# A change to a kernel

A Trainium2 kernel in raw Bass. Each change is traced through the code before it is run; then its result is given, and at the end why.

## The inputs

From the reference program:

~~~python
D_MODEL = 2048
BATCH = 1
SEQ = 256
DEPTH = 1
DEC_BATCH = 1
DEC_SEQ = 32
PAST_LEN = 256
CHUNK = 64
Q_BLOCK = 128
MIX_WIDTH = D_MODEL
W_ATTN = MIX_WIDTH // 2
W_SSM = MIX_WIDTH - W_ATTN
HEAD_DIM = 128
N_HEADS = W_ATTN // HEAD_DIM
SSM_GROUP = 16
N_SSM_GROUPS = W_SSM // SSM_GROUP
SSM_STATE = 64
N_EXPERT_GROUPS = 4
EXPERTS_PER_GROUP = 8
N_EXPERTS = N_EXPERT_GROUPS * EXPERTS_PER_GROUP
TOP_K = 2
D_EXPERT = D_MODEL // 4
MOE_BLOCK = 128
PLE_DIM = 256
ALPHA = (2 * DEPTH) ** 0.25
BETA = (8 * DEPTH) ** -0.25
LN_EPS = 1e-5
kernel_name = 'hymba_sb_s5_hmoe_stream_step'
~~~

The reference program's inputs, by name, type and shape:

~~~text
x_prompt: float32 [1, 256, 2048]
x_sample: float32 [1, 32, 2048]
p_prompt: float32 [1, 1, 256, 256]
p_sample: float32 [1, 1, 32, 256]
cache_k: float32 [1, 1, 256, 8, 128]
cache_v: float32 [1, 1, 256, 8, 128]
state_ssm_re: float32 [1, 1, 64, 64]
state_ssm_im: float32 [1, 1, 64, 64]
ln_in_g: float32 [2048]
ln_in_b: float32 [2048]
w_in: float32 [1, 2048, 4096]
ssm_lam_re: float32 [1, 64, 64]
ssm_lam_im: float32 [1, 64, 64]
ssm_log_step: float32 [1, 64]
ssm_b_re: float32 [1, 64, 64, 16]
ssm_b_im: float32 [1, 64, 64, 16]
ssm_c_re: float32 [1, 64, 16, 64]
ssm_c_im: float32 [1, 64, 16, 64]
ssm_d: float32 [1, 64, 16]
ssm_w_glu: float32 [1, 1024, 1024]
ssm_b_glu: float32 [1, 1024]
g_attn: float32 [1, 1024]
g_ssm: float32 [1, 1024]
w_out: float32 [1, 2048, 2048]
ln1_g: float32 [1, 2048]
ln1_b: float32 [1, 2048]
w_router_group: float32 [1, 2048, 4]
b_router_group: float32 [1, 4]
w_router_expert: float32 [1, 2048, 32]
b_router_expert: float32 [1, 32]
w_exp_gate: float32 [1, 32, 2048, 512]
w_exp_up: float32 [1, 32, 2048, 512]
w_exp_down: float32 [1, 32, 512, 2048]
w_ple_gate: float32 [1, 2048, 2048]
w_ple_proj: float32 [1, 256, 2048]
ln2_g: float32 [1, 2048]
ln2_b: float32 [1, 2048]
~~~

## The kernel

This version passes the check below. Parts that the changes do not touch are left out, as marked.

~~~python
import math
from contextlib import ExitStack
import concourse.bass as bass
from concourse import mybir
P = 128
POOL_PER_PAIR = 84
DVE_PER_CHUNK = 47
F32 = mybir.dt.float32
I32 = mybir.dt.int32
ALU = mybir.AluOpType
ACT = mybir.ActivationFunctionType
AX_X = mybir.AxisListType.X
ds = bass.ds
class OwnOrder:
    def __init__(self, eng, sem):
        self.eng, self.sem, self.base, self.n = eng, sem, 0, 0
    def __call__(self, ins):
        self.n += 1
        return ins.then_inc(self.sem, 1)
    def wait(self):
        self.eng.wait_ge(self.sem, self.base + self.n)
    def enter(self, base):
        self.base, self.n = base, 0
def build(nc, x_prompt, x_sample, p_prompt, p_sample, cache_k, cache_v, state_ssm_re, state_ssm_im,
# ... lines 25 to 30 left out
    _, TP, D = x_prompt.shape
    TS = x_sample.shape[1]
    T = TP + TS
    KC = D // P
    NH, DH = cache_k.shape[3], cache_k.shape[4]
    PAST = cache_k.shape[2]
    W = NH * DH
    NCH = W // P
    NG, NS = ssm_lam_re.shape[1:]
    GC = ssm_d.shape[2]
    NJ = NG * NS // P
    JC = NJ // NCH
    NE, _, FE = w_exp_gate.shape[1:]
    NGRP = w_router_group.shape[2]
    EPG = NE // NGRP
    FC = FE // P
    PLC = w_ple_proj.shape[1] // P
    LN_EPS = 1e-5
    ALPHA = 2.0 ** 0.25
    SCALE = float(DH) ** -0.5
    NEG = -1e30
    TT = [(0, P), (P, P), (2 * P, TS)]
    NT = len(TT)
    assert (TP, TS, PAST, DH, JC, P // NS) == (256, 32, 256, P, 4, 2)
    B = 64
    MB = -(-T // B)
    NOV = T * 2 // B
    assert NOV % 3 == 0 and NE % 4 == 0
    XROWS = 2 * T + B
    YROWS = (NE + NOV) * B
    RW = NGRP + NE
# ... lines 62 to 84 left out
    xs_dram = nc.dram_tensor("rows_by_expert", (XROWS, D), F32, kind="Internal").ap()
    ys_dram = nc.dram_tensor("expert_rows_out", (YROWS, D), F32, kind="Internal").ap()
# ... lines 87 to 95 left out
    with ExitStack() as ctx:
        def sb(name, shape, dt=F32):
            return ctx.enter_context(nc.sbuf_tensor(name, shape, dt))
        def sem(name):
            return ctx.enter_context(nc.semaphore(name))
        bank = ctx.enter_context(nc.psum_tensor("bank", [P, 8, 512], F32))
        xT = sb("xT", [P, KC, T])
        accT = xT
        hT = sb("hT", [P, KC, T])
        mergedT = hT
        w_ring = sb("w_ring", [P, 4, D])
        NEW = 3 * FE * D // (P * D)
        e_ring = sb("e_ring", [P, NEW, D])
        rows = sb("rows", [P, NT, D])
# ... lines 110 to 116 left out
        ident = sb("ident", [P, P])
# ... lines 118 to 122 left out
        pT = sb("pT", [P, PLC, T])
        ple_sig = sb("ple_sig", [P, T])
        ple_tmp = sb("ple_tmp", [P, T])
        w_router = sb("w_router", [P, KC, RW])
        b_router = sb("b_router", [P, RW])
# ... lines 128 to 133 left out
        gate1 = sb("gate1", [P, NT])
        gate2 = sb("gate2", [P, NT])
        NTAB = NE + NOV + 2
        FULL = NTAB + NOV + 1
        tab_f = sb("tab_f", [1, FULL + NE + 2])
        tab = sb("tab", [1, FULL + NE + 2], I32)
        flag = sb("flag", [1, 2])
# ... lines 141 to 143 left out
        def carve(flat, shape, cursor):
            n = int(math.prod(shape))
            v = flat[:, cursor[0]:cursor[0] + n]
            cursor[0] += n
            assert cursor[0] <= flat.shape[1], cursor
            if len(shape) == 1:
                return v
            names = "abcde"[:len(shape)]
            return v.rearrange(f"p ({' '.join(names)}) -> p {' '.join(names)}",
                               **{names[i]: shape[i] for i in range(1, len(shape))})
        def early(*shape):
            return carve(e_flat, shape, used)
# ... lines 156 to 183 left out
        ZW = P + TP + PAST + TS
# ... lines 185 to 205 left out
        route_at, rank_at, place_at = [0], [0], [0]
        def route(*shape):
            return carve(xT_exp[:].rearrange("p k h n -> p (k h n)"), shape, route_at)
        logits = route(NT, RW)
# ... lines 210 to 226 left out
        place = carve(sig_flat, (NT, NE), place_at)
        picked = carve(sig_flat, (NT, NE), place_at)
        sums = sb("sums", [P, 4, NT])
        ov = (ple_sig[0:1, 0:NOV * NE], ple_tmp[0:1, 0:NOV * NE], route(NOV * NE)[0:1])
        sums_ov = sb("sums_ov", [1, NOV])
        in_use = sb("in_use", [1, NOV])
        t_used = [0]
# ... lines 234 to 251 left out
        dve_own = sem("dve_own")
# ... lines 253 to 273 left out
        w_landed = [sem(f"w_landed{s}") for s in range(4)]
        dense_done = sem("dense_done")
# ... lines 276 to 328 left out
        xh_ready = sem("xh_ready")
        gb1_landed = sem("gb1_landed")
        hg_ready = sem("hg_ready")
        h_rows_ready = sem("h_rows_ready")
        hT_ready = sem("hT_ready")
        hT_copied = sem("hT_copied")
        logits_ready = sem("logits_ready")
# ... lines 336 to 339 left out
        idx_ready = sem("idx_ready")
# ... lines 341 to 356 left out
        plg_sig = sem("plg_sig")
        ple_mul = sem("ple_mul")
        ple_done = sem("ple_done")
        all_stored = sem("all_stored")
        gb2_landed = sem("gb2_landed")
# ... lines 362 to 372 left out
        N_GLU = 4 * NCH
        N_OUT = N_GLU + NCH
        N_PLE = N_OUT + KC
        PAD_STORES = 16 * (1 + NOV // 3 + NE // 4)
        LAST_C = NCH
        def further_blocks(eng, body):
            count = eng.value_load(tab[0:1, NTAB + NOV:NTAB + NOV + 1], min_val=0, max_val=NOV)
            with eng.Fori(0, NOV) as i:
                with eng.If(count > i):
                    body(i)
            return count
        def table(eng, own, c, cb, tp1, tp2):
            w = tb[:, cb]
            own(eng.tensor_tensor(w[:, :, :, 0], par[:, 1:3, ds(c * JC, JC)],
                                  ones[:, 0:2 * JC].rearrange("p (r j) -> p r j", r=2), ALU.mult))
            own.wait()
            k = 1
            while k < TP:
                s4 = [P, 2, JC, k]
                own(eng.tensor_tensor(tp1[:, :, :, 0:k], w[:, :, :, 0:k],
                                      w[:, 0:1, :, k - 1:k].to_broadcast(s4), ALU.mult))
                own(eng.tensor_tensor(tp2[:, :, :, 0:k], w[:, :, :, 0:k],
                                      w[:, 1:2, :, k - 1:k].to_broadcast(s4), ALU.mult))
                own.wait()
                own(eng.tensor_tensor(w[:, 0, :, k:2 * k], tp1[:, 0, :, 0:k], tp2[:, 1, :, 0:k], ALU.subtract))
                own(eng.tensor_tensor(w[:, 1, :, k:2 * k], tp1[:, 1, :, 0:k], tp2[:, 0, :, 0:k], ALU.add))
                own.wait()
                k *= 2
            return eng.tensor_tensor(w[:, :, :, TP:T], w[:, :, :, 0:TS],
                                     ones[:, 0:1].unsqueeze(1).unsqueeze(1).to_broadcast([P, 2, JC, TS]), ALU.mult)
        @block.sync
        def _(sp):
            def x_load(t):
                sp.dma_start(rows[0:TT[t][1], t, :], x_src[t]).then_inc(x_landed[t], 16)
            x_load(0)
            for f, src in enumerate(rows_v):
# ... lines 409 to 416 left out
            def settled():
                sp.wait_ge(x_landed[0], 16)
            def w_load(slot, wait, src, width=P):
                if wait is not None:
                    sp.wait_ge(dense_done, wait)
                    settled()
                sp.dma_start(w_ring[:, slot, 0:src.shape[1] * width].rearrange("p (k n) -> p k n", n=width),
                             src).then_inc(w_landed[slot], 16)
# ... lines 425 to 444 left out
            sp.dma_start(b_router[:, 0:NGRP], b_router_group[0].partition_broadcast(P)).then_inc(router_landed, 16)
            sp.dma_start(b_router[:, NGRP:RW], b_router_expert[0].partition_broadcast(P)).then_inc(router_landed, 16)
            with sp.Fori(1, NCH) as c:
                chunk(c, False)
# ... lines 449 to 452 left out
            def expert_piece(b, e, s, first):
                if not first:
                    sp.wait_ge(ew_used, b * NEW + (s + 1 - NEW))
                    settled()
                if s < 8:
                    src = (wg_v, wu_v)[s % 2][:, ds(e, 1), 4 * (s // 2):4 * (s // 2) + 4, :]
                    dst = e_ring[:, s, :].rearrange("p (a k f) -> p a k f", a=1, k=4)
                else:
                    src = wd_v[:, ds(e, 1), s - 8, :]
                    dst = e_ring[:, s:s + 1, :]
                sp.dma_start(dst, src).then_inc(ew_landed[s], 16)
            def expert_load(b, e):
                for s in range(NEW):
                    expert_piece(b, e, s, False)
            sp.wait_ge(merged_s, NCH)
            sp.wait_ge(last_stored, 64)
            sp.wait_ge(pt_copied, PLC)
            for m in range(4, KC):
                w_load(m % 4, N_OUT + m - 3, w_out_v[:, :, m * P:(m + 1) * P])
                expert_piece(0, 0, m - 4, True)
            sp.wait_ge(dense_done, N_PLE)
            sp.dma_start(w_ring[:, 2, :], ln1_g[0].partition_broadcast(P)).then_inc(gb1_landed, 16)
            sp.dma_start(w_ring[:, 3, :], ln1_b[0].partition_broadcast(P)).then_inc(gb1_landed, 16)
            def ple_load(i, wait):
                sp.wait_ge(dense_done, wait)
                settled()
                sp.dma_start(w_ring[:, 0, :].rearrange("p (k n) -> p k n", n=P), w_plg_v[:, :, ds(i * P, P)]).then_inc(w_landed[0], 16)
                sp.dma_start(w_ring[:, 1, 0:PLC * P].rearrange("p (k n) -> p k n", n=P), w_plp_v[:, :, ds(i * P, P)]).then_inc(w_landed[1], 16)
            ple_load(0, N_PLE)
            expert_load(1, 1)
            sp.wait_ge(h_rows_ready, NT)
            sp.dma_start(w_ring[:, 2, :], ln2_g[0].partition_broadcast(P)).then_inc(gb2_landed, 16)
            sp.dma_start(w_ring[:, 3, :], ln2_b[0].partition_broadcast(P)).then_inc(gb2_landed, 16)
            with sp.Fori(1, NE // 2) as i:
                ple_load(i, i * 2 + N_PLE)
                expert_load(i * 2, i * 2)
                expert_load(i * 2 + 1, i * 2 + 1)
            sp.wait_ge(tab_ready, 1)
            def further(i):
                e = sp.value_load(tab[0:1, ds(i + NTAB, 1)], min_val=0, max_val=NE - 1)
                expert_load(i + NE, e)
# ... lines 494 to 499 left out
        def _(pool):
# ... lines 501 to 580 left out
                pool.tensor_tensor(rstd[0:m, t:t + 1], var_eps[0:m, t:t + 1], neg_half[0:m, :], ALU.pow).then_inc(rstd1_ready, 1)
            for t, (_, m) in enumerate(TT):
                pool.wait_ge(hg_ready, t + 1)
                pool.tensor_tensor(rows[0:m, t, :], rows[0:m, t, :], w_ring[0:m, 3, :], ALU.add).then_inc(h_rows_ready, 1)
            pool.wait_ge(idx_ready, 1)
            pool.wait_ge(h_rows_ready, NT)
            for k in range(2):
                for t, (_, m) in enumerate(TT):
                    pool.indirect_dma_start(xs_dram[:, :], bass.IndirectOffsetOnAxis(ap=idx[0:m, k, t:t + 1], axis=0),
                                            rows[0:m, t, :], None).then_inc(rows_sorted, 16)
            pool.wait_ge(all_stored, 1)
            for t, (_, m) in enumerate(TT):
# ... lines 593 to 598 left out
            for t, (_, m) in enumerate(TT):
                pool.wait_ge(fin_g, t + 1)
                pool.tensor_tensor(e_ring[0:m, t, :], e_ring[0:m, t, :], w_ring[0:m, 3, :], ALU.add).then_inc(fin_b, 1)
        @block.scalar
        def _(act):
            def copy(out, in_):
                return act.activation(out, in_, ACT.Copy)
            act.wait_ge(small_landed, 80)
# ... lines 607 to 610 left out
            act.wait_ge(vecT_ready, 1)
            copy(vecT[:], bank[:, 7, 0:nvec]).then_inc(vecT_copied, 1)
            act.wait_ge(vecT_copied, 1)
            for t, (_, m) in enumerate(TT):
# ... lines 615 to 690 left out
            for m in range(NCH + 1):
                if m == 6:
                    act.wait_ge(lastT_ready, 1)
                    copy(last_rows[0:NJ], bank[0:NJ, 6, 0:4 * P].rearrange("p (f n) -> p f n", f=4)).then_inc(last_copied, 1)
                    act.wait_ge(last_copied, 1)
                    for f in range(4):
# ... lines 697 to 699 left out
                if m < NCH:
                    act.wait_ge(dense_done, N_GLU + m + 1)
                    if m >= 2:
                        act.wait_ge(s_ready, m - 1)
                    a = vec_at["b_glu"] + m
                    act.activation(sg[:, m % 2], bank[:, m % 4, 0:T], ACT.Sigmoid, bias=vecT[:, a:a + 1]).then_inc(glu_sig, 1)
                if m:
                    act.wait_ge(s_ready, m)
# ... lines 708 to 710 left out
            for k in range(PLC):
                act.wait_ge(pt_ready, k + 1)
                copy(pT[:, k, :], bank[:, 4 if k else 6, 0:T]).then_inc(pt_copied, 1)
            for t, (_, m) in enumerate(TT):
                act.wait_ge(nm1_ready, t + 1)
                b0 = 4 * (t % 2)
                act.activation(rows[0:m, t, :], bank[0:m, b0:b0 + 4, :].rearrange("p b n -> p (b n)"), ACT.Identity,
                               scale=rstd[0:m, t:t + 1], bias=neg_mean[0:m, t:t + 1]).then_inc(xh_ready, 1)
            for t, (t0, m) in enumerate(TT):
                for q in range(4):
                    act.wait_ge(hT_ready, 4 * t + q + 1)
                    copy(hT[:, 4 * q:4 * q + 4, t0:t0 + m], bank[:, (4, 0, 4)[t] + q, 0:4 * m].rearrange("p (k n) -> p k n", k=4)).then_inc(hT_copied, 1)
            act.wait_ge(exp_in, 1)
            act.activation(e5, d5, ACT.Exp).then_inc(exp_out, 1)
            def by_size(b, further, move):
                if further:
                    move(B)
                    return
                full = act.value_load(tab[0:1, ds(b + FULL, 1)], min_val=0, max_val=1)
                with act.If(full > 0):
                    move(B)
                with act.Else():
                    move(B // 2)
            def x_load(b, further=False):
                row = act.value_load(tab[0:1, ds(b, 1)], min_val=0, max_val=2 * T)
                def move(n):
                    for h in range(2):
                        act.dma_start(x_exp[h * B:h * B + n, :], xs_dram[ds(row, n), h * DH2:(h + 1) * DH2]).then_inc(xe_landed, 16)
                by_size(b, further, move)
            def y_store(b, further):
                def move(n):
                    for h in range(2):
                        act.dma_start(ys_dram[ds(b * B, n), h * DH2:(h + 1) * DH2], y_exp[h * B:h * B + n, :]).then_inc(ye_stored, 16)
                by_size(b, further, move)
            def x_copy(b):
                act.wait_ge(xeT_ready, b + 1)
                copy(xT_exp[:, 0:4].rearrange("p k h n -> p (k h n)"), bank[:, 1, :]).then_inc(xeT_act, 1)
            def expert(b, first, middle=None, further=False):
                act.wait_ge(ew_used, b * NEW + 8)
                act.activation(sig_exp[:], bank[:, 0, 0:FH], ACT.Sigmoid).then_inc(gsig_ready, 1)
                x_copy(b + 1)
                x_load(b + 2, further)
                if middle is not None:
                    middle()
                act.wait_ge(ew_used, b * NEW + NEW)
                if not first:
                    act.wait_ge(ye_stored, b * 32)
                copy(y_exp[:, 0:512], bank[:, 3, :]).then_inc(ye_act, 1)
                act.wait_ge(ye_act, b + 1)
                act.wait_ge(ye_dve, b + 1)
                y_store(b, further)
            def pair(i, first):
                def gate_sig():
                    act.wait_ge(dense_done, i * 2 + (N_PLE + 1))
                    if not first:
                        act.wait_ge(ple_mul, i)
                    act.activation(ple_sig[:], bank[:, 7, 0:T], ACT.Sigmoid).then_inc(plg_sig, 1)
                expert(i * 2, first, gate_sig)
                expert(i * 2 + 1, False)
            act.wait_ge(tab_ready, 1)
            act.wait_ge(rows_sorted, 16 * 2 * NT)
            x_load(0)
            x_copy(0)
            x_load(1)
            pair(0, True)
            with act.Fori(1, NE // 2) as i:
                pair(i, False)
            count = further_blocks(act, lambda i: expert(i + NE, False, further=True))
            act.wait_ge(ye_stored, count * 32 + NE * 32)
            act.wait_ge(xe_landed, count * 32 + (NE + 2) * 32)
            copy(flag[0:1, 0:1], zero_col[0:1, 0:1]).then_inc(all_stored, 1)
            for t, (_, m) in enumerate(TT):
                act.wait_ge(fin_nm, t + 1)
# ... lines 784 to 786 left out
        def _(pe):
            def dense(out, weights, moving, n):
                for k in range(n):
                    last_mm = pe.matmul(out, weights(k), moving[:, k, :], start=(k == 0), stop=(k == n - 1))
                return last_mm
            pe.wait_ge(ident_ready, 1)
            pe.wait_ge(vec_landed, 16 * len(vec_list))
            pe.transpose(bank[:, 7, 0:nvec], v_rows, ident[0:nvec, 0:nvec]).then_inc(vecT_ready, 1)
            pe.wait_ge(xn_ready, NT)
            for k in range(KC):
                if k >= 4:
                    pe.wait_ge(xt_odd if k % 2 else xt_even, (k - 4) // 2 + 1)
                for t, (t0, m) in enumerate(TT):
                    mm = pe.transpose(bank[:, k % 4, t0:t0 + m], rows[0:m, t, k * P:(k + 1) * P], ident[0:m, 0:m])
# ... lines 801 to 809 left out
            def proj(c, s, first):
                pe.wait_ge(w_landed[s], c * 16 + 16)
                if not (first and s < 2):
                    pe.wait_ge(proj_copied, c * 4 + s - 1)
                w = w_ring[:, s, :].rearrange("p (k n) -> p k n", n=P)
                dense(bank[:, s % 2, 0:T], lambda k: w[:, k, :], xT, KC).then_inc(dense_done, 1)
            def bu(c, i, first):
                if not (first and i == 0):
                    pe.wait_ge(bu_used, c * JC + i)
                for r in range(2):
                    mm = pe.matmul(bank[:, 2 + r, 0:T], bcT[32 * i:32 * i + 32, r, :], uT[32 * i:32 * i + 32, :], start=True, stop=True)
                mm.then_inc(bu_ready, 1)
            def y_out(c, h):
                pe.wait_ge(h_ready, c * JC + 2 * h + 2)
                for r in range(2):
                    for i in (2 * h, 2 * h + 1):
                        mm = pe.matmul(bank[32 * i:32 * i + 32, 4, 0:T], bcT[:, 2 + r, 32 * i:32 * i + 32], h_ssm[:, i, r, :],
                                       start=(r == 0), stop=(r == 1))
                mm.then_inc(y_part, 1)
# ... lines 829 to 915 left out
            def glu(m, k0, k1):
                s = m // 2
                w = w_ring[:, s, :].rearrange("p (k n) -> p k n", n=2 * P)
                for k in range(k0, k1):
                    mm = pe.matmul(bank[:, m % 4, 0:T], w[:, k, (m % 2) * P:(m % 2 + 1) * P], zT[:, k, :],
                                   start=(k == 0), stop=(k == NCH - 1))
                return mm
            def glu_start():
                pe.wait_ge(z_done, NCH - 1)
                pe.wait_ge(proj_copied, 4 * NCH)
                pe.wait_ge(bu_used, NJ)
                for m in range(4):
                    if m % 2 == 0:
                        pe.wait_ge(w_landed[m // 2], 16 * (NCH + 1))
                    glu(m, 0, NCH - 1)
            def glu_rest(m):
                pe.wait_ge(z_done, NCH)
                if m >= 4:
                    if m % 2 == 0:
                        pe.wait_ge(w_landed[m // 2], 16 * (NCH + 1))
                    pe.wait_ge(glu_sig, m - 3)
                glu(m, 0 if m >= 4 else NCH - 1, NCH).then_inc(dense_done, 1)
# ... lines 938 to 962 left out
            def out_group(i):
                for s in range(4):
                    pe.wait_ge(w_landed[s], i * 16 + 16 * (NCH + 2))
                    pe.wait_ge(res_ready, i * 4 + (s - 3))
                    w = w_ring[:, s, :].rearrange("p (k n) -> p k n", n=P)
                    dense(bank[:, s, 0:T], lambda k: w[:, k, :], mergedT, KC).then_inc(dense_done, 1)
            pe.wait_ge(merged_a, NCH)
            pe.wait_ge(glu_sig, NCH)
            for k0, k1 in ((0, NCH), (NCH, KC)):
                for s in range(4):
                    if k0 == 0:
                        pe.wait_ge(w_landed[s], 16 * (NCH + 2))
                    else:
                        pe.wait_ge(merged_s, NCH)
# ... lines 977 to 979 left out
                    if k1 == KC:
                        mm.then_inc(dense_done, 1)
            with pe.Fori(1, KC // 4) as i:
                out_group(i)
# ... lines 984 to 990 left out
                    mm = pe.transpose(bank[0:m, 4 * (t % 2) + k // 4, (k % 4) * P:(k % 4 + 1) * P], xT[:, k, t0:t0 + m], ident[:])
                mm.then_inc(nat_ready, 1)
            for t, (t0, m) in enumerate(TT):
                pe.wait_ge(h_rows_ready, t + 1)
                pe.wait_ge(xh_ready, (2, 3, 3)[t])
                for q in range(4):
                    if t == 2:
                        pe.wait_ge(hT_copied, q + 1)
                    for k in range(4):
                        mm = pe.transpose(bank[:, (4, 0, 4)[t] + q, k * m:(k + 1) * m], rows[0:m, t, (4 * q + k) * P:(4 * q + k + 1) * P], ident[0:m, 0:m])
                    mm.then_inc(hT_ready, 1)
            for t, (t0, m) in enumerate(TT):
                pe.wait_ge(hT_copied, 4 * max(t, 1) + 4)
                if t == 0:
                    pe.wait_ge(router_landed, 64)
                for k in range(KC):
                    mm = pe.matmul(bank[0:m, 0, t * RW:(t + 1) * RW], hT[:, k, t0:t0 + m], w_router[:, k, :], start=(k == 0), stop=(k == KC - 1))
                mm.then_inc(logits_ready, 1)
            pe.wait_ge(pick_ready, 1)
            pe.matmul(bank[:, 1, 0:NE], upper[:], pick[:, 0, :], start=True, stop=True)
# ... lines 1011 to 1017 left out
            def x_turn(b):
                pe.wait_ge(xe_landed, b * 32 + 32)
                for c in range(KC // 2):
                    mm = pe.transpose(bank[:, 1 + c // 4, (c % 4) * P:(c % 4 + 1) * P], x_exp[:, c * P:(c + 1) * P], ident[:])
                mm.then_inc(xeT_ready, 1)
            def expert(b, first, middle=None):
                pe.wait_ge(xeT_act, b + 1)
                pe.wait_ge(xeT_dve, b + 1)
                gu = bank[:, 0, :].rearrange("p (g n) -> p g n", g=2)
                for s in range(8):
                    pe.wait_ge(ew_landed[s], b * 16 + 16)
                    w = e_ring[:, s, :].rearrange("p (k f) -> p k f", k=4)
                    for kk in range(4):
                        k = 4 * (s // 2) + kk
                        for h in range(2):
                            mm = pe.matmul(gu[h * B:(h + 1) * B, s % 2, :], xT_exp[:, k % 8, k // 8, :], w[:, kk, h * FH:(h + 1) * FH],
                                           start=(s == 0 and kk == 0), stop=(k == KC - 1), skip_group_check=True)
                    mm.then_inc(ew_used, 1)
                x_turn(b + 1)
                if middle is not None:
                    middle()
                pe.wait_ge(hid_ready, b + 1)
                for c in range(2):
                    mm = pe.transpose(bank[:, 5, c * P:(c + 1) * P], hid[:, c * P:(c + 1) * P], ident[:])
                mm.then_inc(hidT_ready, 1)
                pe.wait_ge(hidT_copied, b + 1)
                if not first:
                    pe.wait_ge(ye_act, b)
                    pe.wait_ge(ye_dve, b)
                for j in range(FC):
                    pe.wait_ge(ew_landed[8 + j], b * 16 + 16)
                    for n in range(2):
                        for h in range(2):
                            mm = pe.matmul(bank[h * B:(h + 1) * B, 3 + n, :], hidT[:, j % 2, j // 2, :],
                                           e_ring[:, 8 + j, h * DH2 + n * 512:h * DH2 + (n + 1) * 512],
                                           start=(j == 0), stop=(j == FC - 1))
                    mm.then_inc(ew_used, 1)
            def pair(i, first):
                def ple_gate():
                    pe.wait_ge(w_landed[0], i * 16 + 16 * (NCH + 2 + KC // 4))
                    if not first:
                        pe.wait_ge(ple_mul, i)
                    w = w_ring[:, 0, :].rearrange("p (k n) -> p k n", n=P)
                    dense(bank[:, 7, 0:T], lambda k: w[:, k, :], hT, KC).then_inc(dense_done, 1)
                def ple_proj():
                    pe.wait_ge(w_landed[1], i * 16 + 16 * (NCH + 2 + KC // 4))
                    pe.wait_ge(plg_sig, i + 1)
                    w = w_ring[:, 1, 0:PLC * P].rearrange("p (k n) -> p k n", n=P)
                    dense(bank[:, 7, 0:T], lambda k: w[:, k, :], pT, PLC).then_inc(dense_done, 1)
                expert(i * 2, first, ple_gate)
                expert(i * 2 + 1, False, ple_proj)
            pe.wait_ge(idx_ready, 1)
            x_turn(0)
            pair(0, True)
            with pe.Fori(1, NE // 2) as i:
                pair(i, False)
            further_blocks(pe, lambda i: expert(i + NE, False))
            pe.wait_ge(ple_done, KC)
            pe.wait_ge(all_stored, 1)
            for t, (t0, m) in enumerate(TT):
# ... lines 1078 to 1083 left out
        def _(dve):
            own = OwnOrder(dve, dve_own)
            TWO_PI = 2.0 * math.pi
            PI_IN = 3.1415925
            PI_HI, ROUND = 6.28125, 12582912.0
# ... lines 1089 to 1093 left out
            def row_stats(t, m, src):
                for q in range(4):
                    own(dve.bn_stats(stats[0:m, t, q, :], src(q)))
                own.wait()
                own(dve.bn_aggr(mean_var[0:m, t, :], stats[0:m, t].rearrange("p q s -> p (q s)")))
                own.wait()
                return dve.tensor_scalar(var_eps[0:m, t:t + 1], mean_var[0:m, t, 1:2], LN_EPS, None, ALU.add)
            def neg_mean_of(t, m):
                return dve.scalar_tensor_tensor(out=neg_mean[0:m, t:t + 1], in0=mean_var[0:m, t, 0:1], scalar=-1.0,
                                                in1=rstd[0:m, t:t + 1], op0=ALU.mult, op1=ALU.mult)
            def f(i, j=None):
                return pr[:, i, :] if j is None else pr[:, i:j, :]
            def halves(i):
                return f(i).rearrange("j (a s) -> j a s", a=2)
# ... lines 1108 to 1244 left out
            def merge(i, n0, src, name, done):
                dve.wait_ge(rms_root, i + 1)
                r = (rms_a, rms_s)[i]
                dve.reciprocal(r, r).then_inc(rms_ready, 1)
                dve.wait_ge(rms_ready, i + 1)
                for m in range(NCH):
                    a = vec_at[name] + m
                    dve.scalar_tensor_tensor(out=mergedT[:, n0 + m, :], in0=src[:, m], scalar=vecT[:, a:a + 1],
                                             in1=r, op0=ALU.mult, op1=ALU.mult).then_inc(done, 1)
            def gated(m):
                dve.wait_ge(glu_sig, m + 1)
                dve.tensor_tensor(ssmT[:, m], zT[:, m], sg[:, m % 2], ALU.mult).then_inc(s_ready, 1)
# ... lines 1257 to 1270 left out
            with dve.Fori(0, KC // 4) as i:
                for s in range(4):
                    dve.wait_ge(dense_done, i * 4 + (N_OUT + s + 1))
                    v = xT[:, ds(i * 4 + s, 1), :].rearrange("p a t -> p (a t)")
                    dve.scalar_tensor_tensor(out=v, in0=v, scalar=ALPHA, in1=bank[:, s, 0:T], op0=ALU.mult,
                                             op1=ALU.add).then_inc(res_ready, 1)
            def ln1_gain(t, m):
                dve.wait_ge(xh_ready, t + 1)
                dve.tensor_tensor(rows[0:m, t, :], rows[0:m, t, :], w_ring[0:m, 2, :], ALU.mult).then_inc(hg_ready, 1)
            own(dve.memset(logits, 0.0))
            for t, (_, m) in enumerate(TT):
                dve.wait_ge(nat_ready, t + 1)
                row_stats(t, m, lambda q: bank[0:m, 4 * (t % 2) + q, :]).then_inc(var1_ready, 1)
                dve.wait_ge(rstd1_ready, t + 1)
                neg_mean_of(t, m).then_inc(nm1_ready, 1)
# ... lines 1286 to 1289 left out
            ln1_gain(NT - 1, TS)
            dve.wait_ge(logits_ready, NT)
            for t, (_, m) in enumerate(TT):
                own(dve.tensor_tensor(logits[0:m, t, :], bank[0:m, 0, t * RW:(t + 1) * RW], b_router[0:m, :], ALU.add))
            own.wait()
            def bc(v, n):
                return v.unsqueeze(2).to_broadcast([P, NT, n])
            def iob(n):
                return io[:, 0:n].unsqueeze(1).to_broadcast([P, NT, n])
            def first_max(v, n, hot, best):
                own(dve.tensor_reduce(best, v, AX_X, ALU.max))
                own.wait()
                own(dve.tensor_tensor(hot, v, bc(best, n), ALU.is_equal))
                own.wait()
                own(dve.scalar_tensor_tensor(out=hot, in0=hot, scalar=-64.0, in1=iob(n), op0=ALU.mult, op1=ALU.add))
                own.wait()
                own(dve.tensor_reduce(r_low, hot, AX_X, ALU.min))
                own.wait()
                own(dve.tensor_tensor(hot, hot, bc(r_low, n), ALU.is_equal))
                own.wait()
# ... lines 1310 to 1341 left out
            def over_tiles(v):
                return v.unsqueeze(1).to_broadcast([P, NT, NE])
# ... lines 1344 to 1357 left out
            def sum_picked(k, pk):
                own(dve.tensor_tensor(picked, pk, place, ALU.mult))
                own.wait()
                own(dve.tensor_reduce(sums[:, k, :], picked, AX_X, ALU.add))
                own.wait()
# ... lines 1363 to 1376 left out
            def blocks(v):
                return v.unsqueeze(1).to_broadcast([1, NOV, NE])
# ... lines 1379 to 1406 left out
            def x_copy(b):
                dve.wait_ge(xeT_ready, b + 1)
                dve.tensor_copy(xT_exp[:, 4:8].rearrange("p k h n -> p (k h n)"), bank[:, 2, :]).then_inc(xeT_dve, 1)
            def expert(b, first, middle=None):
                dve.wait_ge(gsig_ready, b + 1)
                dve.tensor_tensor(hid[:], bank[:, 0, 0:FH], sig_exp[:], ALU.mult).then_inc(gmul_ready, 1)
                dve.wait_ge(gmul_ready, b + 1)
                dve.tensor_tensor(hid[:], hid[:], bank[:, 0, FH:FE], ALU.mult).then_inc(hid_ready, 1)
                x_copy(b + 1)
                dve.wait_ge(hidT_ready, b + 1)
                dve.tensor_copy(hidT[:].rearrange("p c h n -> p (c h n)"), bank[:, 5, 0:FC * B]).then_inc(hidT_copied, 1)
                if middle is not None:
                    middle()
                dve.wait_ge(ew_used, b * NEW + NEW)
                if not first:
                    dve.wait_ge(ye_stored, b * 32)
                dve.tensor_copy(y_exp[:, 512:DH2], bank[:, 4, :]).then_inc(ye_dve, 1)
            def pair(i, first):
                def ple():
                    dve.wait_ge(dense_done, i * 2 + (N_PLE + 2))
                    dve.wait_ge(plg_sig, i + 1)
                    if not first:
                        dve.wait_ge(ple_done, i)
                    dve.tensor_tensor(ple_tmp[:], ple_sig[:], bank[:, 7, 0:T], ALU.mult).then_inc(ple_mul, 1)
                    dve.wait_ge(ple_mul, i + 1)
                    v, h = (u[:, ds(i, 1), :].rearrange("p a t -> p (a t)") for u in (accT, hT))
                    dve.scalar_tensor_tensor(out=v, in0=h, scalar=ALPHA, in1=ple_tmp[:], op0=ALU.mult, op1=ALU.add).then_inc(ple_done, 1)
                expert(i * 2, first)
                expert(i * 2 + 1, False, ple)
            x_copy(0)
            pair(0, True)
            with dve.Fori(1, NE // 2) as i:
                pair(i, False)
            further_blocks(dve, lambda i: expert(i + NE, False))
            dve.wait_ge(gb2_landed, 32)
            for t, (_, m) in enumerate(TT):
                dve.wait_ge(y_gathered[t], 32)
# ... lines 1444 to 1452 left out
                own.wait()
                row_stats(t, m, lambda q: e_ring[0:m, t, q * 512:(q + 1) * 512]).then_inc(fin_var, 1)
                dve.wait_ge(fin_rstd, t + 1)
                neg_mean_of(t, m).then_inc(fin_nm, 1)
                if t:
                    dve.wait_ge(fin_xh, t)
                    v = e_ring[0:P, t - 1, :]
                    dve.tensor_tensor(v, v, w_ring[0:P, 2, :], ALU.mult).then_inc(fin_g, 1)
            dve.wait_ge(fin_xh, NT)
            v = e_ring[0:TS, NT - 1, :]
            dve.tensor_tensor(v, v, w_ring[0:TS, 2, :], ALU.mult).then_inc(fin_g, 1)
_INS = ['x_prompt', 'x_sample', 'p_prompt', 'p_sample', 'cache_k', 'cache_v', 'state_ssm_re', 'state_ssm_im',
        'ln_in_g', 'ln_in_b', 'w_in', 'ssm_lam_re', 'ssm_lam_im', 'ssm_log_step', 'ssm_b_re', 'ssm_b_im',
# ... lines 1466 to 1468 left out
_OUTS = [(1, 256, 2048), (1, 32, 2048), (1, 1, 256, 8, 128), (1, 1, 256, 8, 128), (1, 1, 64, 64), (1, 1, 64, 64),
         (1, 1, 32, 8, 128), (1, 1, 32, 8, 128), (1, 1, 64, 64), (1, 1, 64, 64)]
def kernel(**inputs):
# ... lines 1472 to 1477 left out
    for name in _INS:
        a = _np.ascontiguousarray(inputs[name])
        arrays[f"in_{name}_dram"] = a
        args.append(nc.dram_tensor(f"in_{name}_dram", a.shape, _mybir.dt.from_np(a.dtype), kind="ExternalInput").ap())
    for i, shape in enumerate(_OUTS):
        args.append(nc.dram_tensor(f"out_{i}_dram", shape, _mybir.dt.float32, kind="ExternalOutput").ap())
# ... lines 1484 to 1487 left out
~~~

## The check

Each version is built for the chip and then run in the instruction-level simulator with its race detector on. The run must end, and the outputs must be finite and agree with the reference within bounds. A version can fail by a data race, a semaphore race, a deadlock, NaN or inf, wrong values, a read of memory that it has not written, or a refusal by the build. The simulator fills memory that was never written with NaN and refuses most reads of bytes that still belong to an earlier tile.

## Change 1, to the kernel above

~~~diff
--- before.py
+++ after.py
@@ -134,6 +134,7 @@
         gate1 = sb("gate1", [P, NT])
         gate2 = sb("gate2", [P, NT])
         NTAB = NE + NOV + 2
+        SHARE = 3 * D // 8
         FULL = NTAB + NOV + 1
         tab_f = sb("tab_f", [1, FULL + NE + 2])
         tab = sb("tab", [1, FULL + NE + 2], I32)
@@ -227,7 +228,8 @@
         place = carve(sig_flat, (NT, NE), place_at)
         picked = carve(sig_flat, (NT, NE), place_at)
         sums = sb("sums", [P, 4, NT])
-        ov = (ple_sig[0:1, 0:NOV * NE], ple_tmp[0:1, 0:NOV * NE], route(NOV * NE)[0:1])
+        w_router_flat = w_router[:].rearrange("p k n -> p (k n)")
+        ov = (w_router_flat[0:1, 0:NOV * NE], w_router_flat[0:1, NOV * NE:2 * NOV * NE], route(NOV * NE)[0:1])
         sums_ov = sb("sums_ov", [1, NOV])
         in_use = sb("in_use", [1, NOV])
         t_used = [0]
@@ -329,7 +331,8 @@
         xh_ready = sem("xh_ready")
         gb1_landed = sem("gb1_landed")
         hg_ready = sem("hg_ready")
-        h_rows_ready = sem("h_rows_ready")
+        h_rows_pool = sem("h_rows_pool")
+        h_rows_dve = sem("h_rows_dve")
         hT_ready = sem("hT_ready")
         hT_copied = sem("hT_copied")
         logits_ready = sem("logits_ready")
@@ -373,14 +376,19 @@
         N_GLU = 4 * NCH
         N_OUT = N_GLU + NCH
         N_PLE = N_OUT + KC
+        EARLY_PLE = 4
+        PLE_PAIRS = KC - EARLY_PLE
         PAD_STORES = 16 * (1 + NOV // 3 + NE // 4)
         LAST_C = NCH
         def further_blocks(eng, body):
             count = eng.value_load(tab[0:1, NTAB + NOV:NTAB + NOV + 1], min_val=0, max_val=NOV)
-            with eng.Fori(0, NOV) as i:
-                with eng.If(count > i):
-                    body(i)
+            with eng.If(count > 0):
+                with eng.Fori(0, NOV) as i:
+                    with eng.If(count > i):
+                        body(i)
             return count
+        def hT_bank(t, q):
+            return bank[:, 4 + q, :] if t == 0 else bank[:, q, :] if t == 1 else bank[:, 5, 4 * q * TS:4 * (q + 1) * TS]
         def table(eng, own, c, cb, tp1, tp2):
             w = tb[:, cb]
             own(eng.tensor_tensor(w[:, :, :, 0], par[:, 1:3, ds(c * JC, JC)],
@@ -478,15 +486,21 @@
                 settled()
                 sp.dma_start(w_ring[:, 0, :].rearrange("p (k n) -> p k n", n=P), w_plg_v[:, :, ds(i * P, P)]).then_inc(w_landed[0], 16)
                 sp.dma_start(w_ring[:, 1, 0:PLC * P].rearrange("p (k n) -> p k n", n=P), w_plp_v[:, :, ds(i * P, P)]).then_inc(w_landed[1], 16)
-            ple_load(0, N_PLE)
+            for i in range(EARLY_PLE):
+                ple_load(i, N_PLE + 2 * i)
+                if i == 0:
+                    sp.wait_ge(h_rows_pool, NT)
+                    sp.wait_ge(h_rows_dve, NT)
+                    sp.dma_start(w_ring[:, 2, :], ln2_g[0].partition_broadcast(P)).then_inc(gb2_landed, 16)
+                    sp.dma_start(w_ring[:, 3, :], ln2_b[0].partition_broadcast(P)).then_inc(gb2_landed, 16)
+            ple_load(EARLY_PLE, N_PLE + 2 * EARLY_PLE)
             expert_load(1, 1)
-            sp.wait_ge(h_rows_ready, NT)
-            sp.dma_start(w_ring[:, 2, :], ln2_g[0].partition_broadcast(P)).then_inc(gb2_landed, 16)
-            sp.dma_start(w_ring[:, 3, :], ln2_b[0].partition_broadcast(P)).then_inc(gb2_landed, 16)
-            with sp.Fori(1, NE // 2) as i:
-                ple_load(i, i * 2 + N_PLE)
+            with sp.Fori(1, PLE_PAIRS) as i:
+                ple_load(i + EARLY_PLE, i * 2 + (N_PLE + 2 * EARLY_PLE))
                 expert_load(i * 2, i * 2)
                 expert_load(i * 2 + 1, i * 2 + 1)
+            with sp.Fori(2 * PLE_PAIRS, NE) as b:
+                expert_load(b, b)
             sp.wait_ge(tab_ready, 1)
             def further(i):
                 e = sp.value_load(tab[0:1, ds(i + NTAB, 1)], min_val=0, max_val=NE - 1)
@@ -581,9 +595,10 @@
                 pool.tensor_tensor(rstd[0:m, t:t + 1], var_eps[0:m, t:t + 1], neg_half[0:m, :], ALU.pow).then_inc(rstd1_ready, 1)
             for t, (_, m) in enumerate(TT):
                 pool.wait_ge(hg_ready, t + 1)
-                pool.tensor_tensor(rows[0:m, t, :], rows[0:m, t, :], w_ring[0:m, 3, :], ALU.add).then_inc(h_rows_ready, 1)
+                pool.tensor_tensor(rows[0:m, t, 0:SHARE], rows[0:m, t, 0:SHARE], w_ring[0:m, 3, 0:SHARE], ALU.add).then_inc(h_rows_pool, 1)
             pool.wait_ge(idx_ready, 1)
-            pool.wait_ge(h_rows_ready, NT)
+            pool.wait_ge(h_rows_pool, NT)
+            pool.wait_ge(h_rows_dve, NT)
             for k in range(2):
                 for t, (_, m) in enumerate(TT):
                     pool.indirect_dma_start(xs_dram[:, :], bass.IndirectOffsetOnAxis(ap=idx[0:m, k, t:t + 1], axis=0),
@@ -716,10 +731,12 @@
                 b0 = 4 * (t % 2)
                 act.activation(rows[0:m, t, :], bank[0:m, b0:b0 + 4, :].rearrange("p b n -> p (b n)"), ACT.Identity,
                                scale=rstd[0:m, t:t + 1], bias=neg_mean[0:m, t:t + 1]).then_inc(xh_ready, 1)
-            for t, (t0, m) in enumerate(TT):
+            for t in range(2):
                 for q in range(4):
                     act.wait_ge(hT_ready, 4 * t + q + 1)
-                    copy(hT[:, 4 * q:4 * q + 4, t0:t0 + m], bank[:, (4, 0, 4)[t] + q, 0:4 * m].rearrange("p (k n) -> p k n", k=4)).then_inc(hT_copied, 1)
+                    copy(hT[:, 4 * q:4 * q + 4, t * P:(t + 1) * P], hT_bank(t, q).rearrange("p (k n) -> p k n", k=4)).then_inc(hT_copied, 1)
+            act.wait_ge(hT_ready, 9)
+            copy(hT[:, :, TP:T], bank[:, 5, :].rearrange("p (k n) -> p k n", k=KC)).then_inc(hT_copied, 1)
             act.wait_ge(exp_in, 1)
             act.activation(e5, d5, ACT.Exp).then_inc(exp_out, 1)
             def by_size(b, further, move):
@@ -759,22 +776,26 @@
                 act.wait_ge(ye_act, b + 1)
                 act.wait_ge(ye_dve, b + 1)
                 y_store(b, further)
+            def ple_gate(c, first=False):
+                act.wait_ge(dense_done, c * 2 + (N_PLE + 1))
+                if not first:
+                    act.wait_ge(ple_mul, c)
+                act.activation(ple_sig[:], bank[:, 7, 0:T], ACT.Sigmoid).then_inc(plg_sig, 1)
             def pair(i, first):
-                def gate_sig():
-                    act.wait_ge(dense_done, i * 2 + (N_PLE + 1))
-                    if not first:
-                        act.wait_ge(ple_mul, i)
-                    act.activation(ple_sig[:], bank[:, 7, 0:T], ACT.Sigmoid).then_inc(plg_sig, 1)
-                expert(i * 2, first, gate_sig)
+                expert(i * 2, first, lambda: ple_gate(i + EARLY_PLE))
                 expert(i * 2 + 1, False)
+            for c in range(EARLY_PLE):
+                ple_gate(c, c == 0)
             act.wait_ge(tab_ready, 1)
             act.wait_ge(rows_sorted, 16 * 2 * NT)
             x_load(0)
             x_copy(0)
             x_load(1)
             pair(0, True)
-            with act.Fori(1, NE // 2) as i:
+            with act.Fori(1, PLE_PAIRS) as i:
                 pair(i, False)
+            with act.Fori(2 * PLE_PAIRS, NE) as b:
+                expert(b, False)
             count = further_blocks(act, lambda i: expert(i + NE, False, further=True))
             act.wait_ge(ye_stored, count * 32 + NE * 32)
             act.wait_ge(xe_landed, count * 32 + (NE + 2) * 32)
@@ -991,20 +1012,26 @@
                     mm = pe.transpose(bank[0:m, 4 * (t % 2) + k // 4, (k % 4) * P:(k % 4 + 1) * P], xT[:, k, t0:t0 + m], ident[:])
                 mm.then_inc(nat_ready, 1)
             for t, (t0, m) in enumerate(TT):
-                pe.wait_ge(h_rows_ready, t + 1)
+                pe.wait_ge(h_rows_pool, t + 1)
+                pe.wait_ge(h_rows_dve, t + 1)
                 pe.wait_ge(xh_ready, (2, 3, 3)[t])
+                if t == 2:
+                    pe.wait_ge(hT_copied, 2)
                 for q in range(4):
-                    if t == 2:
-                        pe.wait_ge(hT_copied, q + 1)
                     for k in range(4):
-                        mm = pe.transpose(bank[:, (4, 0, 4)[t] + q, k * m:(k + 1) * m], rows[0:m, t, (4 * q + k) * P:(4 * q + k + 1) * P], ident[0:m, 0:m])
+                        mm = pe.transpose(hT_bank(t, q)[:, k * m:(k + 1) * m], rows[0:m, t, (4 * q + k) * P:(4 * q + k + 1) * P], ident[0:m, 0:m])
+                    if t < 2:
+                        mm.then_inc(hT_ready, 1)
+                if t == 2:
                     mm.then_inc(hT_ready, 1)
-            for t, (t0, m) in enumerate(TT):
-                pe.wait_ge(hT_copied, 4 * max(t, 1) + 4)
                 if t == 0:
                     pe.wait_ge(router_landed, 64)
                 for k in range(KC):
-                    mm = pe.matmul(bank[0:m, 0, t * RW:(t + 1) * RW], hT[:, k, t0:t0 + m], w_router[:, k, :], start=(k == 0), stop=(k == KC - 1))
+                    if k % 4 == 0 and t < 2:
+                        pe.wait_ge(hT_copied, 4 * t + 4 if k == 0 and t == 0 else 4 * t + k // 4 + 1)
+                    elif k == 0:
+                        pe.wait_ge(hT_copied, 9)
+                    mm = pe.matmul(bank[0:m, 4, t * RW:(t + 1) * RW], hT[:, k, t0:t0 + m], w_router[:, k, :], start=(k == 0), stop=(k == KC - 1))
                 mm.then_inc(logits_ready, 1)
             pe.wait_ge(pick_ready, 1)
             pe.matmul(bank[:, 1, 0:NE], upper[:], pick[:, 0, :], start=True, stop=True)
@@ -1052,25 +1079,30 @@
                                            e_ring[:, 8 + j, h * DH2 + n * 512:h * DH2 + (n + 1) * 512],
                                            start=(j == 0), stop=(j == FC - 1))
                     mm.then_inc(ew_used, 1)
+            def ple_gate(c, first=False):
+                pe.wait_ge(w_landed[0], c * 16 + 16 * (NCH + 2 + KC // 4))
+                if not first:
+                    pe.wait_ge(ple_mul, c)
+                w = w_ring[:, 0, :].rearrange("p (k n) -> p k n", n=P)
+                dense(bank[:, 7, 0:T], lambda k: w[:, k, :], hT, KC).then_inc(dense_done, 1)
+            def ple_proj(c):
+                pe.wait_ge(w_landed[1], c * 16 + 16 * (NCH + 2 + KC // 4))
+                pe.wait_ge(plg_sig, c + 1)
+                w = w_ring[:, 1, 0:PLC * P].rearrange("p (k n) -> p k n", n=P)
+                dense(bank[:, 7, 0:T], lambda k: w[:, k, :], pT, PLC).then_inc(dense_done, 1)
             def pair(i, first):
-                def ple_gate():
-                    pe.wait_ge(w_landed[0], i * 16 + 16 * (NCH + 2 + KC // 4))
-                    if not first:
-                        pe.wait_ge(ple_mul, i)
-                    w = w_ring[:, 0, :].rearrange("p (k n) -> p k n", n=P)
-                    dense(bank[:, 7, 0:T], lambda k: w[:, k, :], hT, KC).then_inc(dense_done, 1)
-                def ple_proj():
-                    pe.wait_ge(w_landed[1], i * 16 + 16 * (NCH + 2 + KC // 4))
-                    pe.wait_ge(plg_sig, i + 1)
-                    w = w_ring[:, 1, 0:PLC * P].rearrange("p (k n) -> p k n", n=P)
-                    dense(bank[:, 7, 0:T], lambda k: w[:, k, :], pT, PLC).then_inc(dense_done, 1)
-                expert(i * 2, first, ple_gate)
-                expert(i * 2 + 1, False, ple_proj)
+                expert(i * 2, first, lambda: ple_gate(i + EARLY_PLE))
+                expert(i * 2 + 1, False, lambda: ple_proj(i + EARLY_PLE))
+            for c in range(EARLY_PLE):
+                ple_gate(c, c == 0)
+                ple_proj(c)
             pe.wait_ge(idx_ready, 1)
             x_turn(0)
             pair(0, True)
-            with pe.Fori(1, NE // 2) as i:
+            with pe.Fori(1, PLE_PAIRS) as i:
                 pair(i, False)
+            with pe.Fori(2 * PLE_PAIRS, NE) as b:
+                expert(b, False)
             further_blocks(pe, lambda i: expert(i + NE, False))
             pe.wait_ge(ple_done, KC)
             pe.wait_ge(all_stored, 1)
@@ -1277,6 +1309,8 @@
             def ln1_gain(t, m):
                 dve.wait_ge(xh_ready, t + 1)
                 dve.tensor_tensor(rows[0:m, t, :], rows[0:m, t, :], w_ring[0:m, 2, :], ALU.mult).then_inc(hg_ready, 1)
+                dve.wait_ge(hg_ready, t + 1)
+                dve.tensor_tensor(rows[0:m, t, SHARE:D], rows[0:m, t, SHARE:D], w_ring[0:m, 3, SHARE:D], ALU.add).then_inc(h_rows_dve, 1)
             own(dve.memset(logits, 0.0))
             for t, (_, m) in enumerate(TT):
                 dve.wait_ge(nat_ready, t + 1)
@@ -1290,7 +1324,7 @@
             ln1_gain(NT - 1, TS)
             dve.wait_ge(logits_ready, NT)
             for t, (_, m) in enumerate(TT):
-                own(dve.tensor_tensor(logits[0:m, t, :], bank[0:m, 0, t * RW:(t + 1) * RW], b_router[0:m, :], ALU.add))
+                own(dve.tensor_tensor(logits[0:m, t, :], bank[0:m, 4, t * RW:(t + 1) * RW], b_router[0:m, :], ALU.add))
             own.wait()
             def bc(v, n):
                 return v.unsqueeze(2).to_broadcast([P, NT, n])
@@ -1421,22 +1455,26 @@
                 if not first:
                     dve.wait_ge(ye_stored, b * 32)
                 dve.tensor_copy(y_exp[:, 512:DH2], bank[:, 4, :]).then_inc(ye_dve, 1)
+            def ple(c, first=False):
+                dve.wait_ge(dense_done, c * 2 + (N_PLE + 2))
+                dve.wait_ge(plg_sig, c + 1)
+                if not first:
+                    dve.wait_ge(ple_done, c)
+                dve.tensor_tensor(ple_tmp[:], ple_sig[:], bank[:, 7, 0:T], ALU.mult).then_inc(ple_mul, 1)
+                dve.wait_ge(ple_mul, c + 1)
+                v, h = (u[:, ds(c, 1), :].rearrange("p a t -> p (a t)") for u in (accT, hT))
+                dve.scalar_tensor_tensor(out=v, in0=h, scalar=ALPHA, in1=ple_tmp[:], op0=ALU.mult, op1=ALU.add).then_inc(ple_done, 1)
             def pair(i, first):
-                def ple():
-                    dve.wait_ge(dense_done, i * 2 + (N_PLE + 2))
-                    dve.wait_ge(plg_sig, i + 1)
-                    if not first:
-                        dve.wait_ge(ple_done, i)
-                    dve.tensor_tensor(ple_tmp[:], ple_sig[:], bank[:, 7, 0:T], ALU.mult).then_inc(ple_mul, 1)
-                    dve.wait_ge(ple_mul, i + 1)
-                    v, h = (u[:, ds(i, 1), :].rearrange("p a t -> p (a t)") for u in (accT, hT))
-                    dve.scalar_tensor_tensor(out=v, in0=h, scalar=ALPHA, in1=ple_tmp[:], op0=ALU.mult, op1=ALU.add).then_inc(ple_done, 1)
                 expert(i * 2, first)
-                expert(i * 2 + 1, False, ple)
+                expert(i * 2 + 1, False, lambda: ple(i + EARLY_PLE))
+            for c in range(EARLY_PLE):
+                ple(c, c == 0)
             x_copy(0)
             pair(0, True)
-            with dve.Fori(1, NE // 2) as i:
+            with dve.Fori(1, PLE_PAIRS) as i:
                 pair(i, False)
+            with dve.Fori(2 * PLE_PAIRS, NE) as b:
+                expert(b, False)
             further_blocks(dve, lambda i: expert(i + NE, False))
             dve.wait_ge(gb2_landed, 32)
             for t, (_, m) in enumerate(TT):
~~~

### Trace

1. Inventory, in diff order.
- `SHARE = 3*D//8` = 768.
- `ov[0]`, `ov[1]` move from `ple_sig`/`ple_tmp` to partition 0 of `w_router`.
- `h_rows_ready` splits into `h_rows_pool` and `h_rows_dve`.
- `EARLY_PLE` = 4, `PLE_PAIRS` = 12. `further_blocks` gains an outer `If(count > 0)`. `hT_bank` is added.
- SP: four early PLE loads, the ln2 loads between them, the pair loop to 12, then a loop over experts 24..31.
- Pool: adds columns 0:768 only, and waits on both new semaphores before the scatter.
- ACT: eight hT copies plus one for tile 2; `ple_gate` runs early.
- PE: transposes and logits interleave, logits go to bank 4, and early PLE uses bank 7 before `idx_ready`.
- DVE: adds columns 768:2048, reads logits from bank 4, and runs early `ple`.

2. Sizes of the moved scratch. NOV = 576/64 = 9, so NOV*NE = 288. RW = 4+32 = 36, so `w_router` holds 16*36 = 576 floats per partition. The slices 0:288 and 288:576 fit exactly. Could a write there precede a PE read of `w_router`? The visible routing code on DVE stands behind `dve.wait_ge(logits_ready, NT)`, incremented by the last logits matmul of each tile, and PE waited `router_landed` 64 before the first. The lines that use `ov` are left out; their place after logits rests on the block structure shown (`blocks(v)` is defined there).

3. Row split. DVE `ln1_gain(t)` multiplies all columns, increments `hg_ready`, waits `hg_ready` t+1, then adds on 768:2048. Pool waits the same value and adds on 0:768. The writes are disjoint and both follow the multiply's completion. DVE now reads `w_ring` slot 3. Its wait on `gb1_landed` is in left-out lines. Two DMAs share that semaphore, and the Trainium skill (DMA: Bandwidth & Descriptors) states that with two DMAs in flight on one semaphore a partial count proves neither has landed. Slot 2 was therefore safely readable only at 32, which covers slot 3 too. The wait itself is unseen.

4. Readers of rows. PE waits both semaphores at t+1, and Pool waits both at 3 before the scatters. SP overwrites slots 2 and 3 with ln2 only after `h_rows_pool` 3 and `h_rows_dve` 3, so all four readers of ln1 gain and bias are covered.

5. Transposes, t=0: `xh_ready` 2, so ACT has read banks 4..7 (tile 1); DVE's statistics read them earlier, through `nm1_ready`. PE writes banks 4..7 and `hT_ready` goes 1..4. ACT copies bank 4+q, full 512 columns, k=4, n=128: shapes agree. Logits t=0, k=0 waits `hT_copied` 4, so ACT has finished all of banks 4..7 before bank 4 columns 0:36 are written. The waits at k=4, 8, 12 ask for 2, 3, 4, already met.

6. t=1: `xh_ready` 3 frees banks 0..3, which tile 2's nat data used. PE writes them, `hT_ready` 5..8. Logits k=0,4,8,12 wait 5,6,7,8, which match the copies of k groups 0..3. PE writes bank 4 columns 36:72 while ACT reads banks 0..3, so no bank is shared. `start=True` clears bank 4's bits, not data; t=0's group is closed, so nothing is lost.

7. t=2: `hT_copied` 2 is met, so bank 5 is free. Column offset is 128q + 32k, m=32: last slice is 480:512. Output [128,32] from rows[0:32] with ident[0:32,0:32] is consistent. One increment after q=3, k=3 makes `hT_ready` 9. PE completes matmuls in order, so it covers all 16. ACT copies [P,16,32] to `hT[:, :, 256:288]`, giving 9, and logits k=0 waits 9. The `elif k == 0` branch is reached because t<2 is false. Meanwhile PE writes bank 4 and ACT reads bank 5.

8. Logits read: DVE reads bank 4 after `logits_ready` 3. PE's next visible target is bank 1. The first expert write to bank 4 comes much later, behind `idx_ready`.

9. Early PLE on PE. Does bank 7 still belong to someone? Its last visible use is hT tile 0, q=3, copied before `hT_copied` 4. PE lines after the `upper` matmul are left out, so whether they use bank 7 cannot be stated. c=0: `w_landed[0]` must reach 16*(8+2+4)=224, given by `ple_load(0)`. The gate makes `dense_done` N_PLE+1; ACT reads bank 7 into `ple_sig`, `plg_sig` 1; proj writes bank 7 after `plg_sig` 1, `dense_done` N_PLE+2; DVE multiplies, `ple_mul` 1; gate 1 waits `ple_mul` 1. Every hand-over of bank 7 is closed.

10. `ple_sig` rewrite: ACT c=1 waits `ple_mul` 1, after DVE's read. `ple_tmp` rewrite: DVE waits `ple_done` c. `ple_sig` is now written while DVE may still be routing, exactly what the move of `ov` permits. xT chunk c is overwritten by `ple_done` work; xT's last visible readers, the nat transposes, precede.

11. Deadlock? ACT sits in `ple_gate` before `tab_ready`. DVE reaches `ple(0)` after routing, whose ACT part (`exp_out`) precedes. PE's early PLE follows its routing matmuls. SP's `ple_load(1)` waits N_PLE+2, supplied by PE using only slots 0 and 1 already loaded; the `h_rows` waits depend on Pool and DVE only. `expert_load(1,1)` is after `dense_done` N_PLE+8, made by chunks 0..3 without any expert data. No cycle.

12. Pair loop. i=0: chunk 4, gate waits `ple_mul` 4, `w_landed[0]` 4*16+224 = 288, the fifth load. i=1: SP waits N_PLE+10, made by proj of chunk 4 in expert 1, whose pieces were loaded. i=11: chunk 15, experts 22 and 23; ACT waits N_PLE+31, DVE N_PLE+32. `ple_done` ends at 16 = KC. The rest loop runs b = 24..31 on SP, ACT, PE, DVE: waits are b*NEW+8, b*32, b*16+16, all continuous. b=31 loads row tab[33], within NTAB = 43.

13. `If(count > 0)`: with count zero all iterations were no-ops anyway, so every engine keeps equal counts; `count` is loaded outside the branch. ACT's final waits use it still. Nested control exists already.

14. Possible leftovers of `h_rows_ready` in unseen lines cannot be checked; all printed uses are changed. Added SBUF is nil.

15. Weighing: no printed line shows a fault. The riskiest new access is PE's write of bank 7 with ACT's write of `ple_sig` while DVE still routes. The `ov` move closes the second, `hT_copied` 9 and the `plg_sig`/`ple_mul` waits close the first as far as shown. Remaining doubt lies in left-out routing lines. The forecast is a pass.

Verdict before the run: it passes the check (chance of passing: 85 in 100).

### Result

The version passed the check.

## Why change 1 passed

A near version failed with a data race:

~~~text
RaceCondition: Single-core race (core 0)
WRITE(ple_sig) without proper synchronization with prior op READ(ple_sig) which is DVE instruction #766, but this WRITE is only synchronized with DVE instructions through #727.
Prior Instruction I-4910 : DVE TensorTensor wait:S[dve_own]>=529 out=[dt.float32@xT_exp_set+546:[[1024, 1], [1, 288]]] in=[dt.float32@ple_sig_set:[[288, 1], [1, 288]], dt.float32@sig_exp_set:[[256, 1], [0, 9], [1, 32]]] op=AluOpType.mult  update:S[dve_own]++1
[cut]
~~~

From that version to this one:

~~~diff
--- before.py
+++ after.py
@@ -229,5 +229,6 @@
         picked = carve(sig_flat, (NT, NE), place_at)
         sums = sb("sums", [P, 4, NT])
-        ov = (ple_sig[0:1, 0:NOV * NE], ple_tmp[0:1, 0:NOV * NE], route(NOV * NE)[0:1])
+        w_router_flat = w_router[:].rearrange("p k n -> p (k n)")
+        ov = (w_router_flat[0:1, 0:NOV * NE], w_router_flat[0:1, NOV * NE:2 * NOV * NE], route(NOV * NE)[0:1])
         sums_ov = sb("sums_ov", [1, NOV])
         in_use = sb("in_use", [1, NOV])
@@ -1096,4 +1097,5 @@
                 ple_gate(c, c == 0)
                 ple_proj(c)
+            pe.wait_ge(idx_ready, 1)
             x_turn(0)
             pair(0, True)
~~~

The easiest place to break is the early PLE beside the routing. ACT now runs `ple_gate(c, c == 0)` for four chunks before `act.wait_ge(tab_ready, 1)`. The first writes `ple_sig` after waiting only for `dense_done`. PE supplies that from `hT` and `w_ring`, and no printed wait there follows the end of DVE's routing.

In the near version `ov` still used `ple_sig[0:1, 0:NOV * NE]`. The message shows DVE instruction #766 (I-4910) multiplying with `ple_sig` as input, while the write to `ple_sig` is ordered with DVE only through #727. The writer is not named; likely it is ACT's Sigmoid. The other differing line, `pe.wait_ge(idx_ready, 1)`, stands after PE's early PLE loop, so it cannot order the four early writes of `ple_sig`; the move of `ov` is what removes the reported read.

The passing version puts `ov[0]` and `ov[1]` into `w_router_flat`. Its 16*36 = 576 floats hold exactly two slices of 288. The last printed reader of `w_router` is the logits matmul, which increments `logits_ready`; DVE passes `dve.wait_ge(logits_ready, NT)` before the routing that uses the scratch. `ple_tmp` is both read and written by DVE and was less exposed.

The rule comes from the message and the code: a write needs a wait that covers another engine's last earlier read of the same bytes.

On a chip. No chip run of this version is shown, and a pass in the simulator leaves that open.

The trace in hindsight. Steps 2 and 10 decided it, and step 15 names the right line.
Step 4, "all four readers": three instructions per tile read the ln1 slots, namely DVE's multiply, DVE's add and Pool's add.
Step 7, "Meanwhile PE writes bank 4": the tile 2 logits wait for `hT_copied` 9, which that ACT copy itself gives, so they start after it.
Step 11, "depend on Pool and DVE only": `hg_ready` follows `xh_ready` from ACT, which follows `nat_ready` from PE; still no cycle.
Steps 2, 3, 9 and 14 left doubts on unseen lines (use of `ov`, the `gb1_landed` wait, bank 7, leftover names). The pass settles these for the checker only.

To carry over. When work on one engine is moved ahead of the wait that used to follow another engine's phase, list every buffer it writes and look for scratch views of that buffer used in the phase; new scratch must have its last reader on any other engine covered by a wait already passed.
